# A change to a kernel

A Trainium2 kernel in raw Bass. Each change is traced through the code before it is run; then its result is given, and at the end why.

## The inputs

From the reference program:

~~~python
D_MODEL = 1024
BATCH = 1
SEQ = 256
DEPTH = 2
GRID_W = 64
CTX_LEN = 256
N_EVEN = (DEPTH + 1) // 2
N_ODD = DEPTH // 2
DN_ALPHA = (2 * DEPTH) ** 0.25
DN_BETA = (8 * DEPTH) ** -0.25
LN_EPS = 1e-6
D_FF = 2816
HY_W = D_MODEL // 2
HY_ORDER = 2
HY_IN = (HY_ORDER + 1) * HY_W
HY_EMB = 33
HY_FO = 64
HY_TARGET = 1e-2
HY_FAST = 0.3
HY_SLOW = 1.5
RW_W = D_MODEL - HY_W
RW_N = 64
RW_H = RW_W // RW_N
RW_DECAY_LORA = 64
RW_A_LORA = 64
RW_GATE_LORA = 128
RW_GN_EPS = 64e-5
RW_IN = 3 * RW_W + 2 * RW_DECAY_LORA + 2 * RW_A_LORA + RW_GATE_LORA
EV_IN = HY_IN + RW_IN
GLA_H = 4
GLA_DK = D_MODEL // 2
GLA_DV = D_MODEL
GLA_HK = GLA_DK // GLA_H
GLA_HV = GLA_DV // GLA_H
GLA_GATE_LORA = 16
GLA_NORMALIZER = 16.0
GLA_CHUNK = 64
GLA_EPS = 1e-5
OD_IN = 2 * GLA_DK + 2 * GLA_DV + 2 * GLA_GATE_LORA
kernel_name = "hyena_rwkv7_gla_prefix_trunk"
~~~

The reference program's inputs, by name, type and shape:

~~~text
x: float32 [1, 256, 1024]
c: float32 [1, 1024]
ctx: float32 [1, 256, 1024]
c_ctx: float32 [1024]
ada_w: float32 [2, 1024, 9216]
ada_b: float32 [2, 9216]
ln_g: float32 [2, 3, 1024]
ln_b: float32 [2, 3, 1024]
ffn_wg: float32 [2, 2, 1024, 2816]
ffn_wu: float32 [2, 2, 1024, 2816]
ffn_wd: float32 [2, 2, 2816, 1024]
ev_w_in: float32 [1, 1024, 3456]
ev_w_out: float32 [1, 1024, 1024]
hy_conv_w: float32 [1, 3, 1536]
hy_conv_b: float32 [1, 1536]
hy_f_w1: float32 [1, 33, 64]
hy_f_b1: float32 [1, 64]
hy_f_freq1: float32 [1, 64]
hy_f_w2: float32 [1, 64, 64]
hy_f_b2: float32 [1, 64]
hy_f_freq2: float32 [1, 64]
hy_f_w3: float32 [1, 64, 2048]
hy_skip: float32 [1, 2, 512]
rw_mu: float32 [1, 1920]
rw_w0: float32 [1, 2, 512]
rw_w_up: float32 [1, 2, 64, 512]
rw_a0: float32 [1, 2, 512]
rw_a_up: float32 [1, 2, 64, 512]
rw_g_up: float32 [1, 128, 512]
rw_k_k: float32 [1, 512]
rw_k_a: float32 [1, 512]
rw_r_k: float32 [1, 8, 64]
rw_gn_g: float32 [1, 512]
rw_gn_b: float32 [1, 512]
od_w_in: float32 [1, 1024, 3104]
od_w_out: float32 [1, 1024, 1024]
gla_g_up: float32 [1, 2, 16, 512]
gla_g_b: float32 [1, 2, 512]
gla_norm_g: float32 [1, 256]
~~~

## The kernel

This version passes the check below. Parts that the changes do not touch are left out, as marked.

~~~python
import math
from contextlib import ExitStack
import numpy as np
import concourse.bass as bass
from concourse import mybir
F32 = mybir.dt.float32
F32R = mybir.dt.float32r
U8 = mybir.dt.uint8
ALU = mybir.AluOpType
ACT = mybir.ActivationFunctionType
P = 128
D = 1024
KT = D // P
SEG = 256
NT = 2 * SEG
DEPTH = 2
F = 2816
FT = F // P
GRID_W = 64
ROWS = SEG // GRID_W
ALPHA = (2 * DEPTH) ** 0.25
LN_EPS = 1e-6
HW = 512
CT = HW // P
ZT = 27
HY_EMB, HY_FO = 33, 64
GN_EPS = 64e-5
GLA_EPS = 1e-5
GLA_N = 16.0
HK, HV = 128, 256
DECAY = math.exp(-0.5)
R = 2
PIECE = 1024
PIECES = 4
EVEN_PIECES = [4] * 6 + [3]
ODD_PIECES = [4, 1, 4, 4, 4, 4, 4]
FA = 12
SLOT = 4096
SUBS = 3 * DEPTH
Z_RING = 6
ARENA = 45568
LEVELS = 7
AC = 384
AN = 3 * D // AC
ADA_IN = {0: (1, 2), 2: (3, 4), 3: (5, None)}
ADA_AFTER = ((2, 3, 4, 5, 6, 7, 8, 9), (1, 2, 3, 4, 5, 6, 7, 8))
ADA_START = (40448, 0, 3072, 6144, 9216, 12288, 18688, 21760)
PAR = {}
def _columns():
    at = 0
# ... lines 51 to 53 left out
    at = P
# ... lines 55 to 57 left out
    at = 2 * P
# ... lines 59 to 63 left out
M_UP, M_LO, M_STRICT, M_GLA = 0, LEVELS, 2 * LEVELS, 2 * LEVELS + 4
def constants():
    i = np.arange(P)
    row, col = i[:, None], i[None, :]
# ... lines 68 to 73 left out
    same = row // 64 == col // 64
# ... lines 75 to 103 left out
NMASK = 2 * LEVELS + 6
def _round_bits(x, bits):
    e = math.floor(math.log2(abs(x)))
    s = 2.0 ** (bits - 1 - e)
    return math.floor(x * s) / s
TWO_PI = 2 * math.pi
PI_A = _round_bits(TWO_PI, 10)
PI_B = _round_bits(TWO_PI - PI_A, 11)
PI_C = TWO_PI - PI_A - PI_B
MAGIC = 1.5 * 2.0 ** 23
# ... lines 114 to 134 left out
def program(nc, A, K, out):
    chunks, piece0, arrival, holder = plan()
    with ExitStack() as ctx:
        def sb(name, n, dt=F32, parts=P):
            return ctx.enter_context(nc.sbuf_tensor(name, [parts, n], dt))
# ... lines 140 to 157 left out
        def rounded(name, at, n):
            return nc.alloc_sbuf_tensor_at(name, [P, n], F32R, offset=base + 4 * at)
# ... lines 160 to 167 left out
        psum = ctx.enter_context(nc.psum_tensor("psum", [P, 8, 512], F32))
# ... lines 169 to 178 left out
        bank = [psum[:, b, :] for b in range(8)]
# ... lines 180 to 183 left out
        def S(name):
            if name not in sems:
                sems[name] = ctx.enter_context(nc.semaphore(name))
            return sems[name]
        def col(name, i=0):
            return par[:, PAR[name] + i:PAR[name] + i + 1]
        def slot(n):
            return arena[:, (n % R) * SLOT:(n % R + 1) * SLOT]
        def split_hi(q):
            return w_hi[:, (q % PIECES) * PIECE:(q % PIECES + 1) * PIECE]
        def split_lo(q):
            return w_lo[:, (q % PIECES) * PIECE:(q % PIECES + 1) * PIECE]
        SPAN = 2 * (AN - 1) + 32
        scp = rs[:, 0:KT * SPAN]
        def ada_buf(g, c):
            at = 36864 if g else ADA_START[c]
            return arena[:, at:at + KT * AC].rearrange("p (k n) -> p k n", k=KT)
        def ada_rows(g):
            at = 36864 + KT * AC if g else 24832
            return arena[:, at:at + AC]
        def ada_bank(g):
            return bank[4 if g else 2]
        class Count:
            n = 0
            def step(self):
                self.n += 1
                return 1
# ... lines 211 to 247 left out
        oacc = arena[:, 40448:42496]
        state = arena[:, 42496:43008].rearrange("p (d c v) -> p d c v", d=2, c=CT)
        gate, kk = arena[:, 43008:45056], arena[:, 16384:18432]
        ar = arena[:, 0:4096].rearrange("p (d c e a t) -> p d c e a t", d=2, c=CT, e=2, a=2)
        bk = arena[:, 18432:20480].rearrange("p (d c a t) -> p d c a t", d=2, c=CT, a=2)
        bkt = arena[:, 4096:6144].rearrange("p (d a c) -> p d a c", d=2, a=2)
        nm = arena[:, 6144:10240].rearrange("p (d h a t) -> p d h a t", d=2, h=4, a=4)
        tu = arena[:, 10240:12288].rearrange("p (d a h t) -> p d a h t", d=2, a=2, h=4)
        zs = arena[:, 12288:13312].rearrange("p (d h t) -> p d h t", d=2, h=4)
        xs = arena[:, 13312:14336].rearrange("p (d a h v) -> p d a h v", d=2, a=2, h=4)
        vt = arena[:, 14336:16384].rearrange("p (b c) -> p b c", b=4)
        decays = [[arena[:, 38912 + 512 * i:39424 + 512 * i].rearrange("p (c t) -> p c t", c=CT) for i in range(3)],
                  [at.rearrange("p (c t) -> p c t", c=CT) for at in (tmp[:, 0:512], tmp[:, 512:1024],
# ... lines 261 to 263 left out
        def blocks(ap, m, which):
            lead = " ".join("abc"[:len(ap.shape) - 2])
            return ap.rearrange(f"p {lead} (g s m) -> p {lead} g s m", s=2, m=m)[(slice(None),) * (len(ap.shape)) + (which,)]
        def packed(ap, m):
            return ap.rearrange("p (g m) -> p g m", m=m)
# ... lines 269 to 290 left out
        def piece_at(phase, g, q):
            if phase == "odd_in" and q >= 4:
                return chunks[phase, g][1 + (q - 1) // 4 if q > 4 else 1], (q - 5) % 4 if q > 4 else 0
            return chunks[phase, g][q // 4], q % 4
        def piece_src(phase, g, q):
            n, at = piece_at(phase, g, q)
            s_ = slot(n)
            if phase.startswith("up"):
                return s_.rearrange("p (a k f) -> p a k f", a=2, k=KT)[:, at % 2, :, (at // 2) * P:(at // 2 + 1) * P]
            if phase.startswith("down"):
                return s_[:, at * D:(at + 1) * D]
            if phase == "odd_in" and q == 4:
                return s_[:, 0:KT * P].rearrange("p (k n) -> p k n", k=KT)
            cols = 384 if phase == "even_in" and q >= 24 else 512
            v_ = s_[:, 0:KT * cols].rearrange("p (k n) -> p k n", k=KT)
            if phase == "odd_in" and 9 <= q < 17:
                return v_[:, (at % 2) * 4:(at % 2 + 1) * 4, (at // 2) * 256:(at // 2 + 1) * 256]
            return v_[:, :, at * P:(at + 1) * P]
        def piece_shape(buf, src):
            if len(src.shape) == 2:
                return buf
            return buf.rearrange("p (k n) -> p k n", k=src.shape[1])
        def chunk_of(d, j):
            return j if d == 0 else j ^ 1
        def n_bank(d, cc, q):
            return (2, 3, 4, 5)[2 * cc + q] if d == 0 else (0, 1, 6, 7)[2 * cc + q]
        XCHUNK = lambda d, n: n if d == 0 else 3 - n
        def segments(g):
            return (0, 1) if g < 4 else (1,)
        U_BASE = [KT * (g + (g > 1) + (g > 4)) for g in range(SUBS)]
        FFN = (0, 2, 3, 5)
        LAST = 4
        def tile_at(g, p):
            return (KT - 1 - p, KT - 1 - p) if g in FFN else (p, (3 - p) % KT)
        def stat_banks(g):
            return [bank[tile_at(g, p)[1]] for p in range(3)]
        stat_sum = arena[:, 39936:40448]
        def when_freed():
            at, downs = [], 0
            for g in range(SUBS):
                if g in FFN:
                    f = FFN.index(g)
                    for t0, t1 in ((0, FA), (FA, FT)):
                        at += [(name, FT * f + t + 1) for t in range(t0, t1) for name in ("gate_mm", "gu_ready")]
                        n = t1 - t0
                        last = LAST if t0 else 1
                        at += [("split_used", downs + i + 1) for i in range(n - last)]
# ... lines 338 to 351 left out
        def _(sp):
            def free(n):
                if holder[n]:
                    sp.wait_ge(S("chunk_split"), holder[n])
            def load_ada(g, c):
                w = A["ada_w"][g // 3].rearrange("(k p) n -> p k n", p=P)
                if g and (g, c) != (1, 0):
                    sp.wait_ge(S("ada_used"), AN * g + c)
                at = 3 * D * (g % 3) + AC * c
                sp.dma_start(ada_buf(g, c), w[:, :, at:at + AC]).then_inc(S(f"ada_in{c}"), 16)
            def load_up(phase, g, c0, c):
                l, i = g // 3, (g % 3) // 2
                n = chunks[phase, g][c]
                dst = slot(n).rearrange("p (a k f) -> p a k f", a=2, k=KT)
                free(n)
                for a_, w in enumerate((A["ffn_wg"], A["ffn_wu"])):
                    sp.dma_start(dst[:, a_], w[l, i].rearrange("(k p) f -> p k f", p=P)
                                 [:, :, (c0 + c) * 256:(c0 + c + 1) * 256]).then_inc(S(f"slot{n % R}"), 16)
            def load_down(phase, g, k0, k1, c):
                wd = A["ffn_wd"][g // 3, (g % 3) // 2].rearrange("(k p) d -> p k d", p=P)
                n, k = chunks[phase, g][c], k0 + 4 * c
                m = min(4, k1 - k)
                free(n)
                sp.dma_start(slot(n)[:, 0:m * D].rearrange("p (k d) -> p k d", k=m),
                             wd[:, k:k + m, :]).then_inc(S(f"slot{n % R}"), 16)
            def load_cols(phase, g, w, blocks_, c0=0):
                v = w.rearrange("(k p) n -> p k n", p=P)
                for c, (at, m) in enumerate(blocks_, c0):
                    n = chunks[phase, g][c]
                    free(n)
                    sp.dma_start(slot(n)[:, 0:KT * m].rearrange("p (k n) -> p k n", k=KT),
                                 v[:, :, at:at + m]).then_inc(S(f"slot{n % R}"), 16)
# ... lines 384 to 427 left out
            EVEN = [(512 * c, min(512, ZT * P - 512 * c)) for c in range(7)]
            ODD = [(512, 512), (2048, 128), (0, 512), (1024, 512), (1536, 512), (2080, 512), (2592, 512)]
# ... lines 430 to 455 left out
        def _(act):
            def load(name, dst, src):
                act.dma_start(dst, src).then_inc(S(name), 16)
# ... lines 459 to 504 left out
            def ada_out(g):
                act.wait_ge(S("ada_used"), AN * (g + 1))
                act.activation(ada_rows(g), ada_bank(g)[:, 0:AC], ACT.Copy).then_inc(S("ada_row"), 1)
            def hi(phase, g, q):
                n, pc, src = piece_at(phase, g, q)[0], piece0[phase, g] + q, piece_src(phase, g, q)
                act.wait_ge(S(f"slot{n % R}"), arrival[n])
                if pc >= PIECES:
                    act.wait_ge(S(freed[pc - PIECES][0]), freed[pc - PIECES][1])
                else:
                    act.wait_ge(S("ada_used"), 6)
                act.activation(piece_shape(split_hi(pc), src), src, ACT.Copy).then_inc(S("hi_done"), 1)
            def first_pieces(g, from_, to):
                phase = "even_in" if g == 1 else "odd_in" if g == 4 else "up_a"
                for q in range(from_, to):
                    hi(phase, g, q)
            def filter_out(o):
                act.wait_ge(S("filt_dft"), o + 1)
                for i, b in ((0, 0), (1, 1), (2, 3), (3, 4), (4, 0)):
                    act.activation(kf[:, o, i], bank[b], ACT.Copy).then_inc(S("kf_done"), 1)
                act.wait_ge(S("kf_done"), 6 * o + 5)
                act.activation(kf[0:1, o, 4], bank[5][0:1], ACT.Copy).then_inc(S("kf_done"), 1)
# ... lines 526 to 546 left out
            def h_affine(g):
                T0 = 0 if g < 4 else SEG
                for k in range(KT):
                    act.wait_ge(S("normed"), KT * g + k + 1)
                    act.activation(hv[:, k, T0:NT], hv[:, k, T0:NT], ACT.Identity, scale=col("ln_g", 8 * g + k),
                                   bias=col("ln_b", 8 * g + k)).then_inc(S("h_ready"), 1)
            def ffn_silu(g):
                f = FFN.index(g)
                TN = NT if g < 5 else SEG
                def silu(t):
                    jf = t % 2
                    act.wait_ge(S("gu_ready"), FT * f + t + 1)
                    if FT * f + t >= 2:
                        act.wait_ge(S("hid"), FT * f + t - 1)
                    act.activation(tmp[:, jf * NT:jf * NT + TN], bank[2 * jf][:, 0:TN], ACT.Silu)\
                       .then_inc(S("silu"), 1)
# ... lines 563 to 595 left out
            def out_hi(g, src, k, TN):
                act.activation(uhv[:, k, 0:TN], src[:, 0:TN], ACT.Copy).then_inc(S("u_hi"), 1)
            def even_mixer():
# ... lines 599 to 601 left out
                def turned(n):
                    if n == 0:
                        act.wait_ge(S("chunk_split"), chunks["even_in", 1][5] + 1)
                    act.wait_ge(S("hy_turned"), n + 1)
                    act.activation((vtok, x1tok)[n % 2][:, n // 2], bank[Z_RING + n % 2], ACT.Copy).then_inc(S("vtok"), 1)
# ... lines 607 to 640 left out
                for b in range(4):
                    act.wait_ge(S("v_turned"), b + 1)
                    act.activation(vt[:, b], bank[4 + b], ACT.Copy).then_inc(S("vt"), 1)
                def decays_of(j):
                    for d in range(2):
# ... lines 646 to 666 left out
                for j in range(4):
                    for hf in range(2):
# ... lines 669 to 671 left out
                        for lv in range(1, LEVELS):
                            m = 1 << lv
                            for d in range(2):
                                act.wait_ge(S("z_mm"), 2 * (LEVELS * gi + lv) + d + 1)
                                act.activation(blocks(zs[:, d].rearrange("p h t -> p (h t)"), m, d),
                                               blocks(bank[d], m, d), ACT.Copy).then_inc(S("zs"), 1)
                            if hf == 0 and lv in (2, 4):
                                d = lv // 2 - 1
                                for q in range(2):
                                    act.wait_ge(S("bk_turned"), 4 * j + 2 * d + q + 1)
                                    act.activation(bkt[:, d, q], bank[6 + q], ACT.Copy).then_inc(S("bkt"), 1)
                        for d in range(2):
                            act.wait_ge(S("x_mm"), 2 * gi + d + 1)
                            for q in range(2):
                                dst = xs[:, d, 0].rearrange("p (c q) v -> p q c v", q=2)[:, q]
                                ins = act.activation(dst, bank[2 * d + q][:, 0:128].rearrange("p (c v) -> p c v", c=2),
                                                     ACT.Copy)
                            ins.then_inc(S("xs"), 1)
                act.wait_ge(S("state_new"), 16)
                for k in range(CT):
# ... lines 692 to 795 left out
        def _(pe):
            def mm(dst, w, x, first_, last):
                return pe.matmul(dst, w, x, start=first_, stop=last, skip_group_check=True)
# ... lines 799 to 811 left out
            def mm3(dst, wh, wl, xh, xl, first_, last):
                mm(dst, wh, xh, first_, False)
                mm(dst, wh, xl, False, False)
                return mm(dst, wl, xh, False, last)
# ... lines 816 to 831 left out
            def ada_turn(g):
                pe.wait_ge(S("ada_row"), g + 1)
                for t in range(AC // P):
                    at = AC + 2 * AN * t
                    ins = mm(ada_bank(g)[:, at:at + 2 * AN], ada_rows(g)[:, t * P:(t + 1) * P], sel[:, :], True, True)
                ins.then_inc(S("ada_turned"), 1)
            def ada(g, c):
                pe.wait_ge(S(f"ada_in{c}"), 16 * (g + 1))
                w = ada_buf(g, c)
                for k in range(KT):
                    at, lo = 32 * (k % 4), SPAN * k + 2 * (AN - 1 - c)
                    ins = mm(ada_bank(g)[at:at + 32, 0:AC], scp[:, lo:lo + 32], w[:, k],
                             c == 0 and k < 4, c == AN - 1 and k >= 4)
                ins.then_inc(S("ada_used"), 1)
            def taps_of(o):
                pe.wait_ge(S("taps_free"), o + 1)
                for dr in range(2):
                    for a in range(2):
                        ins = mm(bank[4 + 2 * dr + a], h2[:, a * P:(a + 1) * P],
                                 w3[:, (2 * o + dr) * HW:(2 * o + dr + 1) * HW], True, True)
                ins.then_inc(S("filt_taps"), 1)
            def response_of(o):
                pe.wait_ge(S("taps"), o + 1)
                if o:
                    pe.wait_ge(S("kf_done"), 6 * o)
                for a in range(2):
                    st, en = a == 0, a == 1
                    mm(bank[0], dft[:, a, 0:P], taps[:, 0, a], st, en)
                    mm(bank[1], dft[:, a, P:2 * P], taps[:, 0, a], st, en)
                    mm(bank[3], sin0[:, a], tap_m[:, a], st, en)
                    mm(bank[4], dft[:, a, 3 * P:4 * P], tap_m[:, a], st, en)
                    ins = mm(bank[5][0:1], dft[:, a, 2 * P:2 * P + 1], taps[:, 0, a], st, en)
                ins.then_inc(S("filt_dft"), 1)
            pe.wait_ge(S("h_ready"), KT)
            pe.wait_ge(S("ld_filt"), 16 * 12)
            mm(bank[6][0:HY_FO, 0:SEG], fw1, zT, True, True).then_inc(S("filt_mm"), 1)
            pe.wait_ge(S("sc_ready"), 1)
            ada(0, 0)
            ada(0, 1)
            pe.wait_ge(S("sin_done"), 1)
            mm(bank[7][0:HY_FO, 0:SEG], fw2, h1, True, True).then_inc(S("filt_mm"), 1)
            ada(0, 2)
            ada(0, 3)
# ... lines 875 to 947 left out
            def first_mean(g):
                T0, TN = (0, NT) if g < 4 else (SEG, SEG)
                pe.wait_ge(S("resid"), KT * g + 1)
                mm(stat_banks(g)[0][:, 0:TN], mean_w[:, :], hv[:, tile_at(g, 0)[0], T0:NT], True, True)\
                    .then_inc(S("first_mean"), 1)
            def norm(g):
                TN = NT if g < 4 else SEG
                pe.wait_ge(S("summed"), (KT - 1) * (g + 1))
                mm(stat_banks(g)[1][:, 0:TN], mean_w[:, :], stat_sum[:, 0:TN], True, True).then_inc(S("mean"), 1)
                pe.wait_ge(S("sq_summed"), (KT - 1) * (g + 1))
                mm(stat_banks(g)[2][:, 0:TN], mean_w[:, :], rs[:, 0:TN], True, True).then_inc(S("mean_sq"), 1)
            def project_out(g, phase, TN):
                for i in range(KT):
# ... lines 961 to 972 left out
            def even_mixer():
# ... lines 974 to 1020 left out
                for q in range(20):
                    if q >= 8:
                        pe.wait_ge(S("lora_out"), q - 7)
                    d, c = q // 4, q % 4
                    lo = 64 * (d % 2)
                    if q < 16:
                        w = (w_up if q < 8 else a_up)[lo:lo + 64, c * P:(c + 1) * P]
                        x = bigt[lo:lo + 64, 24 if q < 8 else 25]
                    else:
                        w, x = g_up[:, c * P:(c + 1) * P], bigt[:, 26]
                    mm(bank[q % 8], w, x, True, True).then_inc(S("lora_psum"), 1)
                pe.wait_ge(S("lora_out"), 20)
                pe.wait_ge(S("kk_sq"), 1)
                for i in range(4):
                    mm(bank[i], blk[:, :], prep[:, i * NT:(i + 1) * NT], True, True).then_inc(S("kk_sum"), 1)
                for b in range(4):
                    for c in range(CT):
                        ins = pe.transpose(bank[4 + b][:, c * P:(c + 1) * P], zv[:, c * NT + b * P:c * NT + (b + 1) * P],
                                           ident[:, :])
                    ins.then_inc(S("v_turned"), 1)
                pe.wait_ge(S("bonus_in"), 1)
                pe.wait_ge(S("kk_norm"), 4)
                for i in range(4):
                    mm(bank[i], blk[:, :], bonus[:, i * NT:(i + 1) * NT], True, True).then_inc(S("bonus_sum"), 1)
                pe.wait_ge(S("vt"), 4)
                pe.wait_ge(S("prepared"), 1)
                pe.wait_ge(S("zeroed"), 1)
                for j in range(4):
                    for hf in range(2):
                        gi = 2 * j + hf
                        for d in range(2):
                            if hf == 0:
                                pe.wait_ge(S("slots"), 2 * j + d + 1)
                                pe.wait_ge(S("slots_r"), 2 * j + d + 1)
                            if d and gi:
                                pe.wait_ge(S("o_add"), 4 * gi)
                                pe.wait_ge(S("state_new"), 2 * gi)
                            for cc in range(2):
                                for q in range(2):
                                    mm(bank[n_bank(d, cc, q)], bk[:, d, 2 * hf + cc, q],
                                       ar[:, d, 2 * hf + cc].rearrange("p e a t -> p (e a t)"), True, True)\
                                        .then_inc(S("n_mm"), 1)
                        for lv in range(LEVELS):
                            m = 1 << lv
                            parts = (slice(0, 64), slice(64, P)) if lv < LEVELS - 1 else (slice(0, P),)
                            def by_parts(dst, w, x):
                                for at in parts:
                                    ins = mm(dst[at, at], w[at, at], x[at, at], True, True)
                                return ins
                            for d in range(2):
                                if lv == 0:
                                    pe.wait_ge(S("n_done"), 8 * gi + 8)
                                else:
                                    pe.wait_ge(S("tu"), (2 * (gi * LEVELS + lv - 1) + d + 1) * 2)
                                for hh in range(4):
                                    ins = by_parts(bank[d][:, hh * P:(hh + 1) * P], nm[:, d, hh, 0],
                                                   ident[:, :] if lv == 0 else tu[:, d, 0, hh])
                                ins.then_inc(S("z_mm"), 1)
                            if lv == 0:
                                continue
                            for d in range(2):
                                pe.wait_ge(S("zs"), 2 * (gi * (LEVELS - 1) + lv - 1) + d + 1)
                                if lv < LEVELS - 1:
                                    for hh in range(4):
                                        by_parts(bank[2 + d][:, hh * P:(hh + 1) * P], tu[:, d, 1, hh], zs[:, d, hh])
                                for hh in range(4):
                                    ins = by_parts(bank[4 + d][:, hh * P:(hh + 1) * P], zs[:, d, hh], tu[:, d, 1, hh])
                                ins.then_inc(S("d_mm"), 1)
                            if hf == 0 and lv in (1, 3):
                                d = lv // 2
                                if d:
                                    pe.wait_ge(S("bkt"), 4 * j + 2)
                                for q in range(2):
                                    for c in range(CT):
                                        ins = pe.transpose(bank[6 + q][:, c * P:(c + 1) * P], bk[:, d, c, q],
                                                           ident[:, :])
                                    ins.then_inc(S("bk_turned"), 1)
                        vcol = lambda hh: (4 * hf + hh) * 64
                        for d in range(2):
                            pe.wait_ge(S("tu"), 2 * LEVELS * 2 * (gi + 1))
                            ch = chunk_of(d, j)
                            if hf == 0 and d == 0:
                                pe.wait_ge(S("state_in"), 2 * (j + 1))
                            for hh in range(4):
                                c = 2 * hf + hh // 2
                                dst = bank[2 * d + hh % 2][:, (hh // 2) * 64:(hh // 2 + 1) * 64]
                                mm(dst, ar[:, d, c, hh % 2, 0], state[:, d, c], True, False)
                                ins = mm(dst, nm[:, d, hh, 2], vt[:, ch, vcol(hh):vcol(hh) + 64], False, True)
                            ins.then_inc(S("x_mm"), 1)
                        for d in range(2):
                            pe.wait_ge(S("xs"), 2 * gi + d + 1)
                            for hh in range(4):
                                ins = mm(bank[4 + d][:, hh * 64:(hh + 1) * 64], tu[:, d, 1, hh], xs[:, d, 0, hh],
                                         True, True)
                            ins.then_inc(S("sa_mm"), 1)
                        pe.wait_ge(S("bkt"), 4 * (j + 1))
                        for d in range(2):
                            pe.wait_ge(S("sa"), 2 * gi + d + 1)
                            ch = chunk_of(d, j)
                            for hh in range(4):
                                c, lo = 2 * hf + hh // 2, 64 * (hh % 2)
                                v = vt[:, ch, vcol(hh):vcol(hh) + 64]
                                dst = bank[6 + hh % 2][lo:lo + 64, (2 * d + hh // 2) * P:(2 * d + hh // 2 + 1) * P]
                                mm(dst, xs[:, d, 1, hh], nm[:, d, hh, 1], True, False)
                                mm(dst, v, nm[:, d, hh, 3], False, False)
                                mm(dst, state[:, d, c], ar[:, d, c, hh % 2, 1], False, True)
                                dst = bank[d][lo:lo + 64, (hh // 2) * 64:(hh // 2 + 1) * 64]
                                mm(dst, bkt[:, d, 0, vcol(hh):vcol(hh) + 64], xs[:, d, 1, hh], True, False)
                                ins = mm(dst, bkt[:, d, 1, vcol(hh):vcol(hh) + 64], v, False, True)
                            ins.then_inc(S("os_mm"), 1)
                pe.wait_ge(S("o_add"), 32)
                pe.wait_ge(S("state_new"), 16)
                for i in range(4):
                    mm(bank[i], blk[:, :], oacc[:, i * NT:(i + 1) * NT], True, True).then_inc(S("gn_mean"), 1)
                for i in range(4):
                    pe.wait_ge(S("gn_sq"), i + 1)
                    mm(bank[4 + i], blk[:, :], gn_sq[:, i * NT:(i + 1) * NT], True, True).then_inc(S("gn_var"), 1)
                project_out(1, "even_out", NT)
            def odd_mixer():
                first_pair(4, "odd_in", bank[0:2], slice(0, NT), ("z1_psum", "z1_psum"))
                for i, (q, kind, j) in enumerate(OD_TILES):
                    if i < 2:
                        continue
                    pc = piece0["odd_in", 4] + q
                    pe.wait_ge(S("lo_done"), pc + 1)
                    if i >= 8:
                        pe.wait_ge(S("z1_done"), i - 7)
                    views = [(split_hi(pc + n), split_lo(pc + n)) for n in range(2 if kind == "v" else 1)]
                    kn = KT // len(views)
                    views = [tuple(w.rearrange("p (k n) -> p k n", k=kn) for w in pair) for pair in views]
                    for k in range(KT):
# ... lines 1152 to 1155 left out
                        if kind == "v":
                            tok = slice((j % 4) * P, (j % 4 + 1) * P)
                            ins = mm3(bank[i % 8][:, 0:SEG], uhv[:, k, tok], ulv[:, k, tok], wh, wl, st, en)
                        elif kind in ("k", "gd"):
# ... lines 1160 to 1165 left out
                for q in range(8):
                    mm(bank[q], gup[:, q // 4, (q % 4) * P:(q % 4 + 1) * P], ggd, True, True)\
                        .then_inc(S("lg_psum"), 1)
                pe.wait_ge(S("kout"), 1)
# ... lines 1170 to 1188 left out
                for d in range(2):
                    for b in range(2):
                        for c in range(4):
                            ins = mm(bank[4 + 2 * d + b][:, c * P:(c + 1) * P], kh[:, d, c, b * P:(b + 1) * P],
                                     qh[:, d, c, b * P:(b + 1) * P], True, True)
                        ins.then_inc(S("sc_mm"), 1)
                pe.wait_ge(S("pm"), 4)
# ... lines 1196 to 1244 left out
        def _(ve):
# ... lines 1246 to 1272 left out
            def pad_silu():
                sc2 = scp.rearrange("p (k m) -> p k m", m=SPAN)
                ve.memset(scp, 0.0).then_inc(S("ve_steps"), v.step())
                ve.wait_ge(S("ve_steps"), v.n)
                ve.tensor_copy(sc2[:, :, 2 * AN - 1], sgc[:, 0:8]).then_inc(S("ve_steps"), v.step())
                ve.tensor_copy(sc2[:, :, 2 * AN - 2], sgc[:, 8:16]).then_inc(S("ve_steps"), v.step())
                ve.wait_ge(S("ve_steps"), v.n)
                ve.sem_inc(S("sc_ready"), 1)
# ... lines 1281 to 1337 left out
            def u_low(g, k):
                T0 = 0 if g < 5 else SEG
                ve.wait_ge(S("u_hi"), U_BASE[g] + k + 1)
                ve.tensor_tensor(ulv[:, k, T0:NT], uv[:, k, T0:NT], uhf[:, k, T0:NT], ALU.subtract).then_inc(S("u_lo"), 1)
            def out_lo(g, src, k, TN):
                ve.wait_ge(S("u_hi"), U_BASE[g] + KT + k + 1)
                ve.tensor_tensor(ulv[:, k, 0:TN], src[:, 0:TN], uhf[:, k, 0:TN], ALU.subtract).then_inc(S("u_lo"), 1)
            def ffn_gate(g):
                f = FFN.index(g)
                TN = NT if g < 5 else SEG
# ... lines 1348 to 1375 left out
            def norm(g):
# ... lines 1377 to 1379 left out
                def resid(p):
                    k, b = tile_at(g, p)
                    ve.wait_ge(S("y_done"), KT * g + p + 1)
                    for s in segments(g):
                        lo = s * SEG if g < 4 else 0
                        ins = ve.scalar_tensor_tensor(out=hs[:, k, s], in0=bank[b][:, lo:lo + SEG],
                                                      scalar=modv[:, 24 * (g % 3) + 16 + k, s:s + 1], in1=hs[:, k, s],
                                                      op0=ALU.mult, op1=ALU.add)
                    ins.then_inc(S("resid"), 1)
                def shifted(p):
                    ve.wait_ge(S("resid"), KT * g + p + 1)
                    ve.wait_ge(S("first_out"), g + 1)
                    if p == 2:
                        ve.wait_ge(S("sq"), (KT + 1) * g + 1)
                    if p >= 3:
                        ve.wait_ge(S("sq_summed"), (KT - 1) * g + p - 2)
                    ve.scalar_tensor_tensor(out=pair[p % 2], in0=first_, scalar=-8.0, in1=hv[:, tile_at(g, p)[0], T0:NT],
                                            op0=ALU.mult, op1=ALU.add).then_inc(S("shifted"), 1)
                def add_square(p):
                    ve.wait_ge(S("sq"), (KT + 1) * g + p + 1)
                    if p > 1:
                        ve.wait_ge(S("sq_summed"), (KT - 1) * g + p - 1)
                    ve.tensor_tensor(rs[:, 0:TN], rs[:, 0:TN], pair[p % 2], ALU.add).then_inc(S("sq_summed"), 1)
# ... lines 1403 to 1428 left out
                def centre(k):
                    ve.tensor_tensor(uv[:, k, T0:NT], hv[:, k, T0:NT], mean, ALU.subtract).then_inc(S("centred"), 1)
# ... lines 1431 to 1433 left out
                for k in range(KT):
# ... lines 1435 to 1437 left out
                    if g == 2:
                        turn = lambda ap: ap.rearrange("p (r c) -> p r c", r=ROWS)
                        ve.tensor_tensor(hs[:, k, 0], us[:, k, 0], rs[:, 0:SEG], ALU.mult)
                        ve.tensor_tensor(hs[:, k, 1].rearrange("p (c r) -> p r c", r=ROWS), turn(us[:, k, 1]),
                                         turn(rs[:, SEG:NT]), ALU.mult).then_inc(S("normed"), 1)
                    else:
                        ve.tensor_tensor(hv[:, k, T0:NT], uv[:, k, T0:NT], rs[:, 0:TN], ALU.mult).then_inc(S("normed"), 1)
# ... lines 1445 to 1449 left out
            def even_mixer():
# ... lines 1451 to 1517 left out
                ve.sem_inc(S("sums"), 1)
# ... lines 1519 to 1548 left out
                ve.sem_inc(S("prepared"), 1)
                chunk = lambda ap, ch: three(ap)[:, :, ch * P:(ch + 1) * P]
                def slots_of(j, d):
                    ch = chunk_of(d, j)
                    ve.wait_ge(S("exped"), 2 * j + d + 1)
                    recv, read, key = decays[d]
                    for e in range(2):
                        hp = slice(64 * e, 64 * e + 64)
                        ve.scalar_tensor_tensor(out=ar[hp, d, :, e, 0], in0=chunk(kk, ch)[hp], scalar=-1.0,
                                                in1=recv[hp], op0=ALU.mult, op1=ALU.mult)\
                            .then_inc(S("ve_steps"), v.step())
                    ve.tensor_tensor(bk[:, d, :, 1], chunk(kd[d], ch), key, ALU.mult).then_inc(S("ve_steps"), v.step())
                    ve.tensor_tensor(bk[:, d, :, 0], chunk(aa[d], ch), key, ALU.mult).then_inc(S("ve_steps"), v.step())
                    ve.wait_ge(S("ve_steps"), v.n)
                    ve.sem_inc(S("slots"), 1)
                def scale_state(j, d):
                    ed = edec[:, d, :, chunk_of(d, j)].unsqueeze(2).to_broadcast([P, CT, 64])
                    ve.tensor_tensor(state[:, d], state[:, d], ed, ALU.mult).then_inc(S("state_in"), 1)
                ve.wait_ge(S("edec"), 1)
                for d in range(2):
                    slots_of(0, d)
                    scale_state(0, d)
                ve.wait_ge(S("zeroed"), 1)
                for j in range(4):
                    for hf in range(2):
                        gi = 2 * j + hf
                        for d in range(2):
                            mk = maskv[:, M_STRICT + 2 * d:M_STRICT + 2 * d + 2].rearrange("p m t -> p (m t)")\
                                .unsqueeze(1).to_broadcast([P, 2, 2 * P])
                            for cc in range(2):
                                for q in range(2):
                                    ve.wait_ge(S("n_mm"), 8 * gi + 4 * d + 2 * cc + q + 1)
                                    ve.copy_predicated(nm[:, d, 2 * cc:2 * cc + 2, 2 * q:2 * q + 2]
                                                       .rearrange("p h a t -> p h (a t)"), mk,
                                                       bank[n_bank(d, cc, q)].rearrange("p (b t) -> p b t", b=2))\
                                        .then_inc(S("n_done"), 1)
                        for lv in range(LEVELS):
                            m = 1 << lv
                            for d in range(2):
                                um, tm = (M_UP, M_LO) if d == 0 else (M_LO, M_UP)
                                mask = lambda k, which: blocks(maskv[:, k + lv], m, which).unsqueeze(1)\
                                    .to_broadcast([P, 4, 64 // m, m])
                                wide = lambda ap, which: blocks(ap.rearrange("p (h t) -> p h t", h=4), m, which)
                                if lv == 0:
                                    ve.wait_ge(S("z_mm"), 2 * LEVELS * gi + d + 1)
                                    ve.wait_ge(S("tu_reset"), 2 * gi + d + 1)
                                    if d == 0:
                                        ve.wait_ge(S("n_done"), 8 * (gi + 1))
                                    tsrc = wide(bank[d], d)
                                    usrc = blocks(nm[:, d, :, 0], m, 1 - d)
                                else:
                                    ve.wait_ge(S("d_mm"), 2 * (gi * (LEVELS - 1) + lv - 1) + d + 1)
                                    tsrc = wide(bank[2 + d], d)
                                    usrc = wide(bank[4 + d], 1 - d)
                                if lv < LEVELS - 1:
                                    ve.copy_predicated(blocks(tu[:, d, 0], m, d), mask(tm, d), tsrc)\
                                        .then_inc(S("tu"), 1)
                                    ve.copy_predicated(blocks(tu[:, d, 1], m, 1 - d), mask(um, 1 - d), usrc)\
                                        .then_inc(S("tu"), 1)
                                else:
                                    ve.copy_predicated(blocks(tu[:, d, 1], m, 1 - d), mask(um, 1 - d), usrc)\
                                        .then_inc(S("tu"), 2)
                        if hf == 0:
                            ve.wait_ge(S("state_in"), 2 * (j + 1))
                        for d in range(2):
                            ve.wait_ge(S("sa_mm"), 2 * gi + d + 1)
                            ve.tensor_copy(xs[:, d, 1].rearrange("p h v -> p (h v)"), bank[4 + d][:, 0:256])\
                                .then_inc(S("sa"), 1)
                        ve.wait_ge(S("os_mm"), 2 * gi + 2)
                        for d in range(2):
                            st = state[:, d, 2 * hf:2 * hf + 2]
                            ve.tensor_tensor(st, st, bank[d][:, 0:128].rearrange("p (c v) -> p c v", c=2), ALU.add)\
                                .then_inc(S("ve_steps"), v.step())
                        ve.wait_ge(S("ve_steps"), v.n)
                        for d in range(2):
                            st = state[:, d, 2 * hf:2 * hf + 2]
                            ed = edec[:, d, 2 * hf:2 * hf + 2, chunk_of(d, j)].unsqueeze(2).to_broadcast([P, 2, 64])
                            ve.tensor_tensor(st, st, ed, ALU.mult).then_inc(S("state_new"), 1)
                        if hf and j < 3:
                            slots_of(j + 1, 0)
                        for d in range(2):
                            ch = chunk_of(d, j)
                            for q in range(2):
                                lo = 64 * q
                                dst = three(oacc)[lo:lo + 64, 2 * hf:2 * hf + 2, ch * P:(ch + 1) * P]
                                src = bank[6 + q][lo:lo + 64, 2 * d * P:2 * (d + 1) * P]\
                                    .rearrange("p (c t) -> p c t", c=2)
                                if j % 2 == 0:
                                    ve.tensor_copy(dst, src).then_inc(S("o_add"), 1)
                                else:
                                    ve.tensor_tensor(dst, dst, src, ALU.add).then_inc(S("o_add"), 1)
                        if hf and j < 3:
                            slots_of(j + 1, 1)
                            ve.wait_ge(S("state_new"), 4 * (j + 1))
# ... lines 1643 to 1777 left out
        def _(pool):
            def remainder(phase, g, q):
                pc, src = piece0[phase, g] + q, piece_src(phase, g, q)
                pool.wait_ge(S("hi_done"), pc + 1)
                pool.tensor_tensor(piece_shape(split_lo(pc), src), src, piece_shape(split_hi(pc).bitcast(F32), src),
                                   ALU.subtract).then_inc(S("lo_done"), 1)
                return pc
            def remainders(phase, g, sizes, q=0):
                for count in sizes:
                    for _ in range(count):
                        pc = remainder(phase, g, q)
                        q += 1
                    pool.wait_ge(S("lo_done"), pc + 1)
                    pool.sem_inc(S("chunk_split"), 1)
            def first_phase(g):
                return "even_in" if g == 1 else "odd_in" if g == 4 else "up_a"
# ... lines 1794 to 1806 left out
            def recurrence_resets():
# ... lines 1808 to 1835 left out
                for gi in range(8):
                    j = gi // 2
                    if gi % 2 == 0:
                        for d in range(2):
# ... lines 1840 to 1843 left out
                            for e in range(2):
# ... lines 1845 to 1849 left out
                                pool.tensor_tensor(ar[hp, d, :, e, 1], three(zr)[hp, :, ch * P:(ch + 1) * P],
                                                   decays[d][1][hp], ALU.mult).then_inc(S("readers"), 1)
                            pool.wait_ge(S("readers"), 4 * j + 2 * d + 2)
                            pool.sem_inc(S("slots_r"), 1)
                    if gi:
                        pool.wait_ge(S("sa_mm"), 2 * gi)
                    for d in range(2):
                        pool.tensor_copy(tu[:, d].rearrange("p a h t -> p (a h) t"),
# ... lines 1858 to 1880 left out
OD_TILES = ([(j, "k", j) for j in range(4)] + [(4, "gd", 0)] + [(5 + j, "q", j) for j in range(4)]
            + [(9 + 2 * (j // 4), "v", j) for j in range(16)] + [(17 + j, "og", j) for j in range(8)])
OD_PIECES = 25
def kernel(**inputs):
# ... lines 1885 to 1888 left out
    for name, value in inputs.items():
        arr = np.ascontiguousarray(value)
        arrays["in_" + name] = arr
        A[name] = nc.dram_tensor("in_" + name, arr.shape, mybir.dt.from_np(arr.dtype), kind="ExternalInput").ap()
    for name, arr in constants().items():
        arrays[name] = arr
        K[name] = nc.dram_tensor(name, arr.shape, mybir.dt.from_np(arr.dtype), kind="ExternalInput").ap()
    out = nc.dram_tensor("out", (1, SEG, D), F32, kind="ExternalOutput").ap()
# ... lines 1897 to 1900 left out
~~~

## The check

Each version is built for the chip and then run in the instruction-level simulator with its race detector on. The run must end, and the outputs must be finite and agree with the reference within bounds. A version can fail by a data race, a semaphore race, a deadlock, NaN or inf, wrong values, a read of memory that it has not written, or a refusal by the build. The simulator fills memory that was never written with NaN and refuses most reads of bytes that still belong to an earlier tile. The race detector takes semaphore waits and drains, with what follows from them, as order. Queue order serves between TensorE's matmuls and transposes, except in the row-tile case below; on another engine it does not order a compute instruction's write after an earlier compute instruction's read, whatever the distance. It also counts as data races, when nothing orders them, two engines on one PSUM bank and 32-partition quadrant, reads included; two matmuls from different row tiles of one tiling mode into one bank and quadrant; and two Pool instructions in which different Q7 cores both read or both write the same 16 partitions, the cores being counted from each operand's start partition. A wait on an engine's compute instruction covers its earlier compute instructions. Most reads of SBUF or PSUM bytes last written under another tensor's name are refused, padding included.

## Change 1, to the kernel above

~~~diff
--- before.py
+++ after.py
@@ -1056,10 +1056,13 @@
                                 pe.wait_ge(S("o_add"), 4 * gi)
                                 pe.wait_ge(S("state_new"), 2 * gi)
                             for cc in range(2):
-                                for q in range(2):
-                                    mm(bank[n_bank(d, cc, q)], bk[:, d, 2 * hf + cc, q],
-                                       ar[:, d, 2 * hf + cc].rearrange("p e a t -> p (e a t)"), True, True)\
-                                        .then_inc(S("n_mm"), 1)
+                                for turn in range(2):
+                                    for e in range(2):
+                                        hp, q = slice(64 * e, 64 * e + 64), e ^ turn
+                                        ins = mm(bank[n_bank(d, cc, q)][:, 2 * P * e:2 * P * (e + 1)],
+                                                 bk[hp, d, 2 * hf + cc, q],
+                                                 ar[hp, d, 2 * hf + cc, e].rearrange("p a t -> p (a t)"), True, True)
+                                ins.then_inc(S("n_mm"), 2)
                         for lv in range(LEVELS):
                             m = 1 << lv
                             parts = (slice(0, 64), slice(64, P)) if lv < LEVELS - 1 else (slice(0, P),)
@@ -1117,16 +1120,22 @@
                         for d in range(2):
                             pe.wait_ge(S("sa"), 2 * gi + d + 1)
                             ch = chunk_of(d, j)
-                            for hh in range(4):
-                                c, lo = 2 * hf + hh // 2, 64 * (hh % 2)
-                                v = vt[:, ch, vcol(hh):vcol(hh) + 64]
-                                dst = bank[6 + hh % 2][lo:lo + 64, (2 * d + hh // 2) * P:(2 * d + hh // 2 + 1) * P]
-                                mm(dst, xs[:, d, 1, hh], nm[:, d, hh, 1], True, False)
-                                mm(dst, v, nm[:, d, hh, 3], False, False)
-                                mm(dst, state[:, d, c], ar[:, d, c, hh % 2, 1], False, True)
-                                dst = bank[d][lo:lo + 64, (hh // 2) * 64:(hh // 2 + 1) * 64]
-                                mm(dst, bkt[:, d, 0, vcol(hh):vcol(hh) + 64], xs[:, d, 1, hh], True, False)
-                                ins = mm(dst, bkt[:, d, 1, vcol(hh):vcol(hh) + 64], v, False, True)
+                            for cc in range(2):
+                                c = 2 * hf + cc
+                                heads = [(2 * cc + e, slice(64 * e, 64 * e + 64), bank[6 + e]) for e in range(2)]
+                                v = [vt[:, ch, vcol(hh):vcol(hh) + 64] for hh, _, _ in heads]
+                                out = [b[hp, (2 * d + cc) * P:(2 * d + cc + 1) * P] for _, hp, b in heads]
+                                new = [bank[d][hp, cc * 64:(cc + 1) * 64] for _, hp, _ in heads]
+                                for hh, _, _ in heads:
+                                    mm(out[hh % 2], xs[:, d, 1, hh], nm[:, d, hh, 1], True, False)
+                                for hh, _, _ in heads:
+                                    mm(out[hh % 2], v[hh % 2], nm[:, d, hh, 3], False, False)
+                                for hh, _, _ in heads:
+                                    mm(out[hh % 2], state[:, d, c], ar[:, d, c, hh % 2, 1], False, True)
+                                for hh, _, _ in heads:
+                                    mm(new[hh % 2], bkt[:, d, 0, vcol(hh):vcol(hh) + 64], xs[:, d, 1, hh], True, False)
+                                for hh, _, _ in heads:
+                                    ins = mm(new[hh % 2], bkt[:, d, 1, vcol(hh):vcol(hh) + 64], v[hh % 2], False, True)
                             ins.then_inc(S("os_mm"), 1)
                 pe.wait_ge(S("o_add"), 32)
                 pe.wait_ge(S("state_new"), 16)
~~~

### Trace

1. The diff, hunk by hunk.
- Hunk 1 (TensorE, the `n_mm` matmuls): two K=128, N=512 matmuls per `cc` become four K=64, N=256 matmuls, ordered by `turn`, `e`, with `q = e ^ turn`. It touches `bank[n_bank(d, cc, q)]` by column half, `bk[hp, ...]`, `ar[hp, ..., e]` and `n_mm` (one increment of 2 per `cc`).
- Hunk 2 (TensorE, the `os_mm` matmuls): the `hh` loop becomes a `cc` loop with two heads interleaved. It touches `bank[6]`, `bank[7]`, `bank[d]`, `xs`, `nm`, `vt`, `state`, `ar`, `bkt`, `os_mm`, and the Python names `heads`, `v`, `out`, `new`.

2. Hunk 1, operands. `bk[hp, d, c, q]` is [64, 128] and `ar[hp, d, c, e]` flattened over `a t` is [64, 256]. Both start at partition `64 * e`. The output is 128 partitions × 256 fp32 columns inside one bank. The Trainium skill page "TensorE: Matmul & The Clock Gate" requires the tile row to match the operands' start partition, at 0, 32, 64 or 96; here it is 0 or 64 for both operands. The operands are legal.

3. Hunk 1 by hand, d = 0, cc = 0, banks 2 (q = 0) and 3 (q = 1):
- M1: turn 0, e 0, q 0: rows 0–63, bank 2, columns 0:256.
- M2: turn 0, e 1, q 1: rows 64–127, bank 3, columns 256:512.
- M3: turn 1, e 0, q 1: rows 0–63, bank 3, columns 0:256.
- M4: turn 1, e 1, q 0: rows 64–127, bank 2, columns 256:512.

cc = 1 does the same on banks 4 and 5. For d = 1, `n_bank` gives banks 0, 1, then 6, 7. The pattern does not depend on `gi`, so trips gi = 0, 3 and 7 look the same. All four column halves of each bank pair are written once.

4. Do two row tiles write one bank and quadrant without order? M2 uses row tile 64 and M3 uses row tile 0. Both have K = 64 and M = 128, so they share a tiling mode. Both write bank 3 on partitions 0–127, all four quadrants, and they are adjacent in the queue. M1 and M4 do the same on bank 2. The only semaphore line in the block is `ins.then_inc(S("n_mm"), 2)`, attached to M4, and TensorE has no `pe.wait_ge` or drain between M1 and M4. The Trainium skill page "PSUM — Partial Sum Buffer" states that different row tiles cannot access one bank at the same time and that software must synchronise them. It also records that disjoint addresses in the same bank and quadrant still collide. The check excludes row tiles from queue order. The XOR separates M1 from M2 and M3 from M4 by bank, but it places M2 and M3 on the same bank. This is a race, first at gi = 0, d = 0, cc = 0, on every schedule.

5. Do the K = 64 matmuls of the passing code say otherwise?
- `by_parts` writes `dst[at, at]`: row tile 0 to partitions 0–63, row tile 64 to partitions 64–127. The quadrants differ.
- The LoRA loop uses `lo = 0` for q = 0–3 and 8–11, and `lo = 64` for q = 4–7 and 12–15, into `bank[q % 8]`. Banks 0–3 see row tile 0 and banks 4–7 see row tile 64, with `lora_out` waits before reuse.

Neither puts two row tiles on one bank and quadrant. The finding of step 4 stands.

6. Hunk 1, the `n_mm` counts. Each `cc` adds 2, each `d` adds 4, each `gi` adds 8, as before. VectorE waits for `8 * gi + 4 * d + 2 * cc + q + 1`.
- gi = 0: waits 1, 2, ..., 8 against values 2, 4, 6, 8. Wait 1 and wait 2 are both met by M4 of cc = 0.
- gi = 3, d = 1, cc = 0: waits 29 and 30, met at 30.
- gi = 7, d = 1, cc = 1: waits 63 and 64, met at 64.

One engine increments, and the TensorE page states that matmuls end in program order. Each odd wait therefore has one increment that meets it, after both banks are complete. No deadlock and no ambiguous wait arise.

7. Hunk 1, values and first reads. `slots_of` writes `ar[hp, d, :, e, 0]` and Pool writes `ar[hp, d, :, e, 1]`, covered by the unchanged `slots` and `slots_r` waits. The new matmuls read exactly those partitions and a subset of `bk`. The old form also contracted over the other 64 partitions of `ar[:, d, c, e]`. The lines behind `zeroed` that would fill those are in `recurrence_resets`, left out. Every new matmul has start and stop True, so M4's start clears bits in bank 2 but leaves M1's data, and nothing accumulates there afterwards in this block.

8. Hunk 2 by hand, d = 0, cc = 0.
- `out[0]` is `bank[6][0:64, 0:128]` and `out[1]` is `bank[7][64:128, 0:128]`.
- `new[0]` is `bank[0][0:64, 0:64]` and `new[1]` is `bank[0][64:128, 0:64]`.
- For d = 1, cc = 1: `out` columns are 384:512 and `new` is `bank[1]`, columns 64:128.

These match the old `dst` with `hh // 2 = cc`, `hh % 2 = e`. All have K = 128, so there is one row tile.

9. Does interleaving break an accumulation group? The two `out` groups are in different banks. The two `new` groups share `bank[d]`: `new[0]` writes quadrants 0–1 and `new[1]` writes quadrants 2–3. A start clears bits only over the quadrants it writes, so `new[1]`'s start leaves `new[0]`'s bits set. The cc = 0 groups finish before cc = 1 starts. The sums are preserved.

10. Hunk 2, semaphores. `ins.then_inc(S("os_mm"), 1)` stays on the last matmul of each `d`. VectorE's wait `2 * gi + 2` gives 2 at gi = 0 and 16 at gi = 7, as before. No wait was removed.

11. Hunk 2, names. `out = [...]` and `v = [...]` are assigned inside TensorE's `even_mixer`, with no `nonlocal` in the printed lines, so they are locals there. `program`'s `out` and VectorE's `v.step()` counter are untouched. `v` was already assigned locally in the old loop. Whether the left-out lines 974–1020 use `out` cannot be seen. The comprehensions read `b`, `hp`, `d`, `cc`, `ch`, all defined at that point.

12. Weighing. Hunk 2 closes on banks, quadrants and counts. Hunk 1 closes on shapes, values and `n_mm`, but not on row tiles. M2 and M3 write bank 3 from row tiles 64 and 0, and M1 and M4 write bank 2 from row tiles 0 and 64, with no wait or drain between them. That fault is present on every schedule and comes before any matmul of hunk 2. The forecast is a PSUM bank race at the first `n_mm` group.

Verdict before the run: it fails with a data race (chance of passing: 5 in 100).

### Result

The version failed with a data race.

~~~text
PsumBankConflict: PSUM bank conflict (core 0): PE WRITE(psum) and the earlier PE WRITE(psum) both use PSUM bank 3, partitions 0-31, and nothing orders them: the earlier instruction is PE instruction #2659 and engine PE is only synchronized with PE instructions through #2657. PSUM collision: two Tensor Engine matmuls from different row tiles (stationary operands at SBUF partitions 64 and 0, tiling mode 64x128) write the same PSUM bank quadrant (partitions 0-127 and 0-127) without ordering. The PE array runs different row tiles of one tiling mode concurrently; on trn2 this is NRT error 1004 (PSUM_COLLISION) at 4 or more fp32 columns per matmul and silently wrong sums at 1-2 columns.
Prior Instruction I-5794 :  PE Matmult out=[dt.float32@psum_set+1792:[[4096, 128], [1, 256]]] in=[dt.float32@arena_set+2916608:[[45568, 64], [1, 256]], dt.float32@arena_set+2934912:[[45568, 64], [1, 128]]] start_tensor_calc=True stop_tensor_calc=True tile_size=(64, 128) tile_position=(64, 0) 
Current Instruction I-5795 :  PE Matmult out=[dt.float32@psum_set+1536:[[4096, 128], [1, 256]]] in=[dt.float32@arena_set:[[45568, 64], [1, 256]], dt.float32@arena_set+18560:[[45568, 64], [1, 128]]] start_tensor_calc=True stop_tensor_calc=True tile_size=(64, 128) tile_position=(0, 0) 
~~~

## Trying a fix

Step 4 found it: I-5794 is M2 (row tile 64, bank 3, upper columns) and I-5795 is M3 (row tile 0, same bank). Giving each bank one row tile needs no wait between them: the bank must follow `e`, the column half `q`, and VectorE's `nm` view must match.

~~~diff
--- before.py
+++ after.py
@@ -1060,5 +1060,5 @@
                                     for e in range(2):
                                         hp, q = slice(64 * e, 64 * e + 64), e ^ turn
-                                        ins = mm(bank[n_bank(d, cc, q)][:, 2 * P * e:2 * P * (e + 1)],
+                                        ins = mm(bank[n_bank(d, cc, e)][:, 2 * P * q:2 * P * (q + 1)],
                                                  bk[hp, d, 2 * hf + cc, q],
                                                  ar[hp, d, 2 * hf + cc, e].rearrange("p a t -> p (a t)"), True, True)
@@ -1588,6 +1588,6 @@
                                 for q in range(2):
                                     ve.wait_ge(S("n_mm"), 8 * gi + 4 * d + 2 * cc + q + 1)
-                                    ve.copy_predicated(nm[:, d, 2 * cc:2 * cc + 2, 2 * q:2 * q + 2]
-                                                       .rearrange("p h a t -> p h (a t)"), mk,
+                                    ve.copy_predicated(nm[:, d, 2 * cc + q].rearrange("p a t -> p (a t)")
+                                                       .rearrange("p (b t) -> p b t", b=2), mk,
                                                        bank[n_bank(d, cc, q)].rearrange("p (b t) -> p b t", b=2))\
                                         .then_inc(S("n_done"), 1)
~~~

Banks 2, 4, 0 and 6 now see only row tile 0, and banks 3, 5, 1 and 7 only row tile 64, within this block. Each VectorE copy moves one head, `2 * cc + q`, and the same mask serves both of its column halves. Counts stay at 8 per `gi`. The new risk is a layout or view slip, or a left-out reader of single `n_done` counts; the printed waits take all eight, so passing is likely. Chance of passing: 88 in 100.

The patched version passed the check.

The pass confirms one row tile per bank in this block, the new `nm` view and the `n_mm` steps of 2, together with the unchanged `os_mm` rewrite; no part was tested alone, and the patched version was not run on a chip. The patch cures the fault, adds no wait, and keeps the K = 64 split and the alternation of row tiles. No other printed place needs the same mend.

## Why change 1 failed

The rule comes from the Trainium skill page "PSUM — Partial Sum Buffer": matmuls from different row tiles must not use one bank and quadrant at the same time, and software has to order them. Before the change these matmuls had K = 128, one row tile, so queue order served. A chip would be harmed: the page records error 1004 from 4 fp32 columns per matmul, and these write 256.

The trace in hindsight. Step 4 decided it, from the table in step 3, and the message bears out both.

Step 7 placed the `zeroed` writes in `recurrence_resets` without printed lines to show it. Step 11 left open whether left-out lines use `out`; the patched version was built and ran to the end, which settles that doubt. It keeps the increment of 2 on `n_mm` and the `os_mm` rewrite as the change wrote them, so its pass bears out step 6 and steps 8–10. The M1/M4 conflict on bank 2 was not reported by any run and rests on the code.

To carry over. When a K = 128 matmul is split into K = 64 halves starting at partitions 0 and 64, list bank and output quadrants for every pair of matmuls that no drain, and no wait that covers the earlier one, puts in order, not only for neighbours. Two row tiles of one tiling mode that are left unordered on one bank and quadrant can collide even at disjoint columns.
